# A change to a kernel

A Trainium2 kernel in Tile. Each change is traced through the code before it is run; then its result is given, and at the end why.

## The inputs

From the reference program:

~~~python
D_MODEL = 2048
BATCH = 1
SEQ = 256
DEPTH = 1
DEC_BATCH = 8
DEC_SEQ = 8
PAST_LEN = 2048
PAGE_SIZE = 128
N_META = 16
D_HALF = D_MODEL // 2
DK_A = 128
DV_A = 128
H_A = D_HALF // DV_A
H_B = 4
DV_B = D_HALF // H_B
DK_B = DV_B // 2
ALPHA_RANK = 16
GATE_TEMP = 16.0
D_MIX = H_A * DV_A + H_B * DV_B
D_FF = 5632
CHUNK = 64
EPS = 1e-6
PROJ_WIDTHS = (H_A * DK_A, H_A * DK_A, H_A * DV_A, H_A * DV_A,
               H_B * DK_B, H_B * DK_B, H_B * DV_B, H_B * DV_B, ALPHA_RANK)
D_IN_PROJ = sum(PROJ_WIDTHS)
SPLIT_IDX = [int(v) for v in np.cumsum(PROJ_WIDTHS)[:-1]]
kernel_name = "hymba_hgrn2_gla_macaron_step"
_drawn_inputs = setup_inputs
def setup_inputs(seed: int = 0) -> dict:
    key = jax.random.key(seed)
    ks = jax.random.split(key, 24)
    nrm = lambda k, shape, s: jax.random.normal(k, shape, jnp.float32) * s
    gain = lambda k, shape: 1.0 + nrm(k, shape, 0.02)
    return {
        "x_prompt": nrm(ks[0], (BATCH, SEQ, D_MODEL), 1.0),
        "x_sample": nrm(ks[1], (DEC_BATCH, DEC_SEQ, D_MODEL), 1.0),
        "state_hgrn": nrm(ks[2], (DEPTH, DEC_BATCH, H_A, DK_A, DV_A), 0.5),
        "state_gla": nrm(ks[3], (DEPTH, DEC_BATCH, H_B, DK_B, DV_B), 0.5),
        "meta_tokens": nrm(ks[4], (N_META, D_MODEL), 1.0),
        "lb_logits": nrm(ks[5], (DEPTH + 1, H_A * DK_A), 0.5),
        "ffn1_norm": gain(ks[6], (DEPTH, D_MODEL)),
        "w_ffn1_in": nrm(ks[7], (DEPTH, D_MODEL, 2 * D_FF), D_MODEL ** -0.5),
        "w_ffn1_out": nrm(ks[8], (DEPTH, D_FF, D_MODEL), D_FF ** -0.5),
        "mix_norm": gain(ks[9], (DEPTH, D_MODEL)),
        "w_in": nrm(ks[10], (DEPTH, D_MODEL, D_IN_PROJ), D_MODEL ** -0.5),
        "w_alpha_up": nrm(ks[11], (DEPTH, ALPHA_RANK, H_B * DK_B), ALPHA_RANK ** -0.5),
        "b_alpha": nrm(ks[12], (DEPTH, H_B * DK_B), 0.1),
        "gnorm_a": gain(ks[13], (DEPTH, H_A * DV_A)),
        "gnorm_b": gain(ks[14], (DEPTH, H_B * DV_B)),
        "w_out": nrm(ks[15], (DEPTH, D_MIX, D_MODEL), D_MIX ** -0.5),
        "ffn2_norm": gain(ks[16], (DEPTH, D_MODEL)),
        "w_ffn2_in": nrm(ks[17], (DEPTH, D_MODEL, 2 * D_FF), D_MODEL ** -0.5),
        "w_ffn2_out": nrm(ks[18], (DEPTH, D_FF, D_MODEL), D_FF ** -0.5),
        "final_norm": gain(ks[19], (D_MODEL,)),
    }
def setup_inputs(seed=0):
    import zlib
    import numpy as np
    out = dict(_drawn_inputs(seed))
    spreads = {}
    factors = {'ffn1_norm': 4.801,
     'gnorm_a': 7.553,
     'gnorm_b': 7.755,
     'ffn2_norm': 8.0,
     'final_norm': 2.907}
    for name, (base, spread) in spreads.items():
        noise = np.random.default_rng([zlib.crc32(name.encode()), seed]).standard_normal(out[name].shape)
        drawn = base * np.exp(spread * noise) if base else spread * noise
        out[name] = __import__('jax').numpy.asarray(drawn.astype(out[name].dtype))
    for name, factor in factors.items():
        out[name] = (out[name] * factor).astype(out[name].dtype)
    return out
~~~

## The kernel

This version passes the check below.

~~~python
from contextlib import ExitStack
import concourse.bass as bass
import concourse.tile as tile
from concourse import mybir
F32 = mybir.dt.float32
F32R = mybir.dt.float32r
AF = mybir.ActivationFunctionType
ALU = mybir.AluOpType
AX = mybir.AxisListType
PSUM = bass.MemoryType.PSUM
P = 128
D = 2048
KT = D // P
SEQ = 256
NB = 8
NS = 64
META = 16
NO = SEQ + NS
NT = NO + META
FF = 5632
FT = FF // P
FG = 4
FPG = FT // FG
HA = 8
HB = 4
EPS = 1e-6
QSCALE = 128 ** -0.5
GATE_TEMP = 16.0
LEVELS = (1, 2, 4, 8, 16)
UNIT = 1024
HEADS = [("a", 0), ("a", 1), ("b", 0), ("b", 1), ("b", 2), ("b", 3),
         ("a", 2), ("a", 3), ("a", 4), ("a", 5), ("a", 6), ("a", 7)]
def head_ktiles(kind, i):
    return [i] if kind == "a" else [HA + 2 * i, HA + 2 * i + 1]
WOUT_ORDER = [k for hd in HEADS for k in head_ktiles(*hd)]
PASSES = [WOUT_ORDER[4 * i:4 * i + 4] for i in range(4)]
C_ID = 0
C_MASK = 128
C_SEL = C_MASK + 192
C_NEGK = C_SEL + 32
C_NEGV = C_NEGK + 1
C_SEQ = C_NEGV + 1
C_ALL = C_SEQ + 4
V_N1, V_NM, V_N2, V_NF = 0, 16, 32, 48
V_GA = 64
V_GB = 72
V_LB = 80
V_BA = 96
V_ALL = 100
def hybrid_step(tc, xT, w1i, w1o, win, wal, wup, wou, w2i, w2o, vec, cst_in, s0a, s0b,
                y, spa, spb, ssa, ssb):
    nc = tc.nc
    ctx = ExitStack()
    with ctx:
        cst = ctx.enter_context(tc.tile_pool(name="cst", bufs=1))
        rawp = ctx.enter_context(tc.tile_pool(name="rawp", bufs=3))
        whp = ctx.enter_context(tc.tile_pool(name="whp", bufs=3))
        wlp = ctx.enter_context(tc.tile_pool(name="wlp", bufs=3))
        tmp = ctx.enter_context(tc.tile_pool(name="tmp", bufs=2))
        psm = ctx.enter_context(tc.tile_pool(name="psm", bufs=1, space=PSUM))
        h = cst.tile([P, KT, NT], F32, name="h")
        uh = cst.tile([P, KT, NT], F32R, name="uh")
        ul = cst.tile([P, KT, NT], F32R, name="ul")
        v = cst.tile([P, V_ALL], F32, name="v")
        con = cst.tile([P, C_ALL], F32, name="con")
        ones = cst.tile([P, 3, P], F32, name="ones")
        eps = cst.tile([P, 1], F32, name="eps")
        R = cst.tile([P, NT], F32, name="R")
        acc = cst.tile([P, NT], F32, name="acc")
        nc.sync.dma_start(v, vec)
        for k in range(KT):
            nc.sync.dma_start(h[:, k], xT[:, k])
        nc.gpsimd.memset(ones[:, 0], 1.0 / D)
        nc.gpsimd.memset(ones[:, 1], 1.0 / 128)
        nc.gpsimd.memset(ones[:, 2], 1.0 / 256)
        nc.gpsimd.memset(eps, EPS)
        def bank(tag, name, bufs):
            return psm.tile([P, 512], F32, tag=tag, name=name, bufs=bufs)
        def mmbank(name):
            return bank("mm", name, 3)
        def stage(src, cols, name):
            r = rawp.tile([P, UNIT], F32, tag="raw", name="r" + name)
            nc.sync.dma_start(r[:, :cols], src)
            a = whp.tile([P, UNIT], F32R, tag="wh", name="a" + name)
            nc.scalar.copy(a[:, :cols], r[:, :cols])
            b = wlp.tile([P, UNIT], F32R, tag="wl", name="b" + name)
            nc.vector.tensor_tensor(out=b[:, :cols], in0=r[:, :cols], in1=a[:, :cols].bitcast(F32),
                                    op=ALU.subtract)
            return a, b
        def mm3(ps, units, xs):
            n = len(xs)
            k = 0
            for a, b, j0, kt in units:
                for j in range(j0, j0 + kt):
                    s = slice(j * P, (j + 1) * P)
                    xh, xl = xs[k]
                    nc.tensor.matmul(ps, a[:, s], xh, start=(k == 0), stop=False)
                    nc.tensor.matmul(ps, a[:, s], xl, start=False, stop=False)
                    nc.tensor.matmul(ps, b[:, s], xh, start=False, stop=(k == n - 1))
                    k += 1
            assert k == n
        def proj(src, n, name):
            units = [(*stage(src[:, q * UNIT:(q + 1) * UNIT], UNIT, f"{name}_{q}"), 0, 8) for q in range(2)]
            ps = mmbank("p" + name)[:, :n]
            mm3(ps, units, [(uh[:, k, :n], ul[:, k, :n]) for k in range(KT)])
            return ps
        def split(dst_h, dst_l, src):
            nc.scalar.copy(dst_h, src)
            nc.vector.tensor_tensor(out=dst_l, in0=src, in1=dst_h.bitcast(F32), op=ALU.subtract)
        def sumsq(k, n):
            sq = tmp.tile([P, NT], F32, tag="t0", name="sq")
            nc.scalar.activation(sq[:, :n], h[:, k, :n], AF.Square)
            if k == 0:
                nc.vector.tensor_copy(acc[:, :n], sq[:, :n])
            else:
                nc.vector.tensor_tensor(out=acc[:, :n], in0=acc[:, :n], in1=sq[:, :n], op=ALU.add)
        def normsplit(k, n, voff):
            u = tmp.tile([P, NT], F32, tag="t1", name="u")
            nc.vector.tensor_scalar(u[:, :n], h[:, k, :n], v[:, voff + k:voff + k + 1], None, op0=ALU.mult)
            split(uh[:, k, :n], ul[:, k, :n], u[:, :n])
        def rsq(dst, src, n):
            t = tmp.tile([P, NT], F32, tag="t2", name="lnv")
            nc.scalar.activation(t[:, :n], src, AF.Ln, bias=eps)
            nc.scalar.activation(dst, t[:, :n], AF.Exp, scale=-0.5)
        def rstd(n):
            ps = mmbank("pr")[:, :n]
            nc.tensor.matmul(ps, ones[:, 0], acc[:, :n], start=True, stop=True)
            rsq(R[:, :n], ps, n)
        def ffn(tagn, wi, wo, n, after):
            with tc.tile_pool(name="hid" + tagn, bufs=2) as hidp:
                hid = {}
                def gin(g):
                    hh = hidp.tile([P, FPG, n], F32R, tag="hh", name="hh")
                    hl = hidp.tile([P, FPG, n], F32R, tag="hl", name="hl")
                    hid[g] = (hh, hl)
                    for j in range(FPG):
                        m = (g * FPG + j) * 2
                        pg = proj(wi[m], n, f"{tagn}g{m}")
                        pu = proj(wi[m + 1], n, f"{tagn}u{m}")
                        gs = tmp.tile([P, NT], F32, tag="t0", name="gs")[:, :n]
                        sg = tmp.tile([P, NT], F32, tag="t1", name="sg")[:, :n]
                        us = tmp.tile([P, NT], F32, tag="t2", name="us")[:, :n]
                        nc.vector.tensor_tensor(out=gs, in0=pg, in1=R[:, :n], op=ALU.mult)
                        nc.scalar.activation(sg, gs, AF.Sigmoid)
                        nc.vector.tensor_tensor(out=us, in0=pu, in1=R[:, :n], op=ALU.mult)
                        nc.vector.tensor_tensor(out=gs, in0=gs, in1=sg, op=ALU.mult)
                        nc.vector.tensor_tensor(out=us, in0=us, in1=gs, op=ALU.mult)
                        split(hh[:, j], hl[:, j], us)
                def gout(g):
                    hh, hl = hid[g]
                    for m in range(KT):
                        src = wo[g * KT + m]
                        units = [(*stage(src[:, :768], 768, f"{tagn}o{g}_{m}a"), 0, 6),
                                 (*stage(src[:, 768:], 640, f"{tagn}o{g}_{m}b"), 0, 5)]
                        ps = mmbank("po")[:, :n]
                        mm3(ps, units, [(hh[:, j], hl[:, j]) for j in range(FPG)])
                        nc.vector.scalar_tensor_tensor(out=h[:, m, :n], in0=ps, scalar=0.5, in1=h[:, m, :n],
                                                       op0=ALU.mult, op1=ALU.add)
                        if g == FG - 1:
                            after(m)
                for g in range(FG):
                    gin(g)
                    if g:
                        gout(g - 1)
                gout(FG - 1)
        def enter(voff, n):
            def f(k):
                normsplit(k, n, voff)
                sumsq(k, n)
            return f
        e1 = enter(V_N1, NT)
        for k in range(KT):
            e1(k)
        rstd(NT)
        nc.sync.dma_start(con, cst_in)
        ffn("f1", w1i, w1o, NT, enter(V_NM, NT))
        rstd(NT)
        with ExitStack() as mx:
            one = mx.enter_context(tc.tile_pool(name="mone", bufs=1))
            two = mx.enter_context(tc.tile_pool(name="mtwo", bufs=2))
            ident = con[:, C_ID:C_ID + P]
            lbt = one.tile([P, 5, HA], F32, name="lbt")
            l0 = v[:, V_LB:V_LB + HA]
            l1 = v[:, V_LB + HA:V_LB + 2 * HA]
            mxl, e0, e1_, lb, om = (lbt[:, i] for i in range(5))
            nc.vector.tensor_tensor(out=mxl, in0=l0, in1=l1, op=ALU.max)
            nc.vector.tensor_tensor(out=e0, in0=l0, in1=mxl, op=ALU.subtract)
            nc.vector.tensor_tensor(out=e1_, in0=l1, in1=mxl, op=ALU.subtract)
            nc.scalar.activation(e0, e0, AF.Exp)
            nc.scalar.activation(e1_, e1_, AF.Exp)
            nc.vector.tensor_tensor(out=e1_, in0=e0, in1=e1_, op=ALU.add)
            nc.vector.reciprocal(e1_, e1_)
            nc.vector.tensor_tensor(out=lb, in0=e0, in1=e1_, op=ALU.mult)
            nc.vector.tensor_scalar(om, lb, -1.0, 1.0, op0=ALU.mult, op1=ALU.add)
            at = [one.tile([P, 2, P], F32, name=f"at{i}") for i in range(2)]
            ats = [one.tile([NS, NS], F32, name=f"ats{i}") for i in range(2)]
            for t in at + ats:
                nc.gpsimd.memset(t, 0.0)
            wup_sb = one.tile([32, 512], F32, name="wup_sb")
            nc.sync.dma_start(wup_sb[0:16], wup)
            nc.sync.dma_start(wup_sb[16:32], wup)
            wal_r = rawp.tile([P, UNIT], F32, tag="raw", name="wal_r")[:, :256].rearrange("p (k c) -> p k c", k=KT)
            nc.sync.dma_start(wal_r, wal)
            wal_s = whp.tile([P, UNIT], F32R, tag="wh", name="wal_s")[:, :512].rearrange("p (k c) -> p k c", k=KT)
            nc.scalar.copy(wal_s[:, :, 0:16], wal_r)
            nc.vector.tensor_tensor(out=wal_s[:, :, 16:32], in0=wal_r, in1=wal_s[:, :, 0:16].bitcast(F32),
                                    op=ALU.subtract)
            pal = mmbank("pal")[0:32, :NT]
            for k in range(KT):
                nc.tensor.matmul(pal, wal_s[:, k], uh[:, k], start=(k == 0), stop=False)
                nc.tensor.matmul(pal, wal_s[:, k], ul[:, k], start=False, stop=(k == KT - 1))
            al = one.tile([32, NT], F32, name="al")
            nc.vector.tensor_tensor(out=al, in0=pal, in1=R[0:32], op=ALU.mult)
            def scbank(name):
                return bank("sc", name, 3)
            def chain(hd, q, k, g):
                def lev(name, n):
                    return one.tile([P, n], F32, tag=name, name=name,
                                    bufs=2 if name in ("Q128", "T8", "T128") else 1)
                q1 = lev("Q1", NO)
                nc.vector.tensor_tensor(out=q1, in0=q, in1=g[:, :NO], op=ALU.mult)
                Q = {0: q, 1: q1}
                K = {0: k, 1: k}
                T = {1: g}
                b = 1
                while b < 128:
                    nq = NO if b < 8 else SEQ
                    nk = NT if b < 16 else SEQ
                    qn = lev(f"Q{2 * b}", nq)
                    kn = lev(f"K{2 * b}", nk)
                    def halves(a, n, b=b):
                        w = a[:, :n].rearrange("p (c s t) -> p c s t", s=2, t=b)
                        return w[:, :, 0], w[:, :, 1]
                    ql, qr = halves(Q[b], nq)
                    dl, dr = halves(qn, nq)
                    Tb = T[b].rearrange("p (c s) -> p c s", s=2)
                    tl, tr = Tb[:, :, 0], Tb[:, :, 1]
                    cq, ck = nq // (2 * b), nk // (2 * b)
                    nc.vector.tensor_tensor(out=dr, in0=qr, op=ALU.mult,
                                            in1=tl[:, :cq].unsqueeze(2).broadcast_to([P, cq, b]))
                    nc.vector.tensor_copy(dl, ql)
                    kl, kr = halves(K[b], nk)
                    dl, dr = halves(kn, nk)
                    nc.vector.tensor_tensor(out=dl, in0=kl, op=ALU.mult,
                                            in1=tr[:, :ck].unsqueeze(2).broadcast_to([P, ck, b]))
                    nc.vector.tensor_copy(dr, kr)
                    nt = (NT if b < 4 else (NT if b == 4 else SEQ)) // (2 * b)
                    tn = lev(f"T{2 * b}", nt if nt % 2 == 0 else nt + 1)
                    nc.vector.tensor_tensor(out=tn[:, :nt], in0=tl[:, :nt], in1=tr[:, :nt], op=ALU.mult)
                    T[2 * b] = tn
                    Q[2 * b] = qn
                    K[2 * b] = kn
                    b *= 2
                return Q, K, T
            def scan(n, hd, Q, K, T, vs, gates, otiles):
                kind, hi = hd
                ndv = len(vs)
                dv = P * ndv
                A1 = scbank("A1")
                A2 = scbank("A2")
                lv = (0,) + LEVELS
                for i, b in enumerate(lv):
                    for c in range(2):
                        for g in range(4):
                            s = slice(128 * c + 32 * g, 128 * c + 32 * g + 32)
                            nc.tensor.matmul(A1[32 * g:32 * g + 32, 192 * c + 32 * i:192 * c + 32 * i + 32],
                                             K[b][:, s], Q[b][:, s], start=True, stop=True)
                for i, b in enumerate(lv[:4]):
                    for g in range(2):
                        s = slice(SEQ + 32 * g, SEQ + 32 * g + 32)
                        nc.tensor.matmul(A1[32 * g:32 * g + 32, 384 + 32 * i:384 + 32 * i + 32],
                                         K[b][:, s], Q[b][:, s], start=True, stop=True)
                for c in range(2):
                    for o in (0, 64):
                        ks = slice(128 * c + o, 128 * c + o + 32)
                        qs = slice(128 * c + o + 32, 128 * c + o + 64)
                        nc.tensor.matmul(A2[o:o + 32, 32 * c:32 * c + 32], K[32][:, ks], Q[32][:, qs],
                                         start=True, stop=True)
                for c in range(2):
                    nc.tensor.matmul(A2[0:64, 64 + 64 * c:128 + 64 * c], K[64][:, 128 * c:128 * c + 64],
                                     Q[64][:, 128 * c + 64:128 * c + 128], start=True, stop=True)
                A = at[n % 2]
                As = ats[n % 2]
                am = two.tile([P, 512], F32, tag="am", name="am", bufs=1)
                mk = con[:, C_MASK:C_MASK + 192]
                nc.vector.tensor_tensor(out=am[:, :384].rearrange("p (c m) -> p c m", c=2), op=ALU.mult,
                                        in0=A1[:, :384].rearrange("p (c m) -> p c m", c=2),
                                        in1=mk.unsqueeze(1).broadcast_to([P, 2, 192]))
                nc.vector.tensor_tensor(out=am[0:64, 384:], in0=A1[0:64, 384:], in1=mk[0:64, :128], op=ALU.mult)
                ac = two.tile([P, 2, 32], F32, tag="ac", name="ac", bufs=1)
                nc.vector.tensor_reduce(out=ac, in_=am[:, :384].rearrange("p (c l t) -> p c t l", c=2, l=6),
                                        axis=AX.X, op=ALU.add)
                for g in range(4):
                    r = slice(32 * g, 32 * g + 32)
                    nc.vector.tensor_copy(A[r, :, r], ac[r])
                for g in range(2):
                    r = slice(32 * g, 32 * g + 32)
                    nc.vector.tensor_reduce(out=As[r, r], in_=am[r, 384:].rearrange("p (l t) -> p t l", l=4),
                                            axis=AX.X, op=ALU.add)
                nc.scalar.copy(A[0:32, :, 32:64], A2[0:32, 0:64].rearrange("p (c t) -> p c t", c=2))
                nc.scalar.copy(A[64:96, :, 96:128], A2[64:96, 0:64].rearrange("p (c t) -> p c t", c=2))
                nc.scalar.copy(A[0:64, :, 64:128], A2[0:64, 64:192].rearrange("p (c t) -> p c t", c=2))
                yield
                ktok = two.tile([P, 3, P], F32, tag="ktok", name="ktok", bufs=1)
                vtok = two.tile([P, 3, 256], F32, tag="vtok", name="vtok", bufs=1)
                def totok(dst, srcs):
                    tp = scbank("tp")
                    for i, sr in enumerate(srcs):
                        w = sr.shape[-1]
                        nc.tensor.transpose(tp[:w, i * P:i * P + P], sr, ident)
                    nc.scalar.copy(dst[:, 0:2], tp[:, 0:256].rearrange("p (c k) -> p c k", c=2))
                    nc.scalar.copy(dst[0:80, 2], tp[0:80, 256:384])
                totok(ktok, [K[128][:, 0:128], K[128][:, 128:256], K[16][:, SEQ:NT]])
                for d in range(ndv):
                    totok(vtok[:, :, d * P:d * P + P], [vs[d][:, 0:128], vs[d][:, 128:256], vs[d][:, SEQ:NT]])
                def stacked(src, neg, tag):
                    rp = two.tile([P, 2, 4, 32], F32, tag="rp", name="rp", bufs=1)
                    nc.scalar.copy(rp, src[:, SEQ:NO].rearrange("p (w t) -> p w t", w=2).unsqueeze(2)
                                   .broadcast_to([P, 2, 4, 32]))
                    tp = scbank("tq")
                    for w in range(2):
                        nc.tensor.transpose(tp[:, w * P:w * P + P], rp[:, w].rearrange("p r t -> p (r t)"), ident)
                    hi_ = two.tile([P, 256], F32R, tag="hi_", name="hi_", bufs=1)
                    nc.scalar.copy(hi_, tp[:, :256])
                    o = two.tile([P, 256], F32R, tag=tag, name=tag, bufs=1)
                    nc.vector.scalar_tensor_tensor(out=o, in0=hi_.bitcast(F32), scalar=con[:, neg:neg + 1],
                                                   in1=tp[:, :256], op0=ALU.mult, op1=ALU.add)
                    return o
                kst = stacked(K[8], C_NEGK, "kst")
                vex = {}
                for d in range(ndv):
                    vst = stacked(vs[d], C_NEGV, "vst")
                    for w in range(2):
                        vx = two.tile([P, 4, P], F32R, tag="vx", name="vx", bufs=4)
                        for j in range(4):
                            nc.vector.tensor_scalar(vx[:, j], vst[:, w * P:w * P + P].bitcast(F32),
                                                    con[:, C_SEQ + j:C_SEQ + j + 1], None, op0=ALU.mult)
                        vex[w, d] = vx
                s0 = []
                if kind == "a":
                    st = two.tile([P, NB, P], F32, tag="s0", name="s0", bufs=3)
                    nc.sync.dma_start(st, s0a[hi])
                    s0 = [st[:, 0:4], st[:, 4:8]]
                else:
                    for w in range(2):
                        st = two.tile([P, 4, 256], F32, tag="s0", name="s0", bufs=3)
                        nc.sync.dma_start(st, s0b[hi, w])
                        s0.append(st)
                X = scbank("X")
                for w in range(2):
                    for g in range(4):
                        nc.tensor.matmul(X[32 * g:32 * g + 32, w * dv:w * dv + dv],
                                         Q[8][:, SEQ + 32 * w:SEQ + 32 * w + 32], s0[w][:, g], start=True, stop=True)
                xs = two.tile([P, 512], F32, tag="am", name="xs", bufs=1)
                nc.scalar.copy(xs[:, :2 * dv], X[:, :2 * dv])
                S = []
                for c, kk, vv in ((0, ktok[64:80, 2], vtok[64:80, 2, :dv]),
                                  (1, ktok[:, 0], vtok[:, 0, :dv]), (2, ktok[:, 1], vtok[:, 1, :dv])):
                    kv = scbank("kv")[:, :dv]
                    nc.tensor.matmul(kv, kk, vv, start=True, stop=True)
                    sn = two.tile([P, 256], F32, tag=f"S{c}", name=f"S{c}", bufs=1)[:, :dv]
                    if c == 0:
                        nc.scalar.copy(sn, kv)
                    else:
                        nc.vector.scalar_tensor_tensor(out=sn, in0=S[-1], scalar=T[128][:, c - 1:c], in1=kv,
                                                       op0=ALU.mult, op1=ALU.add)
                    S.append(sn)
                nc.sync.dma_start((spa if kind == "a" else spb)[:, hi], S[2])
                yield
                op = []
                for d in range(ndv):
                    o = bank("o", "o", 2)[:, :NO]
                    dd = slice(d * P, d * P + P)
                    for c in range(2):
                        r = slice(128 * c, 128 * c + 128)
                        nc.tensor.matmul(o[:, r], vtok[:, c, dd], A[:, c], start=True, stop=False)
                        nc.tensor.matmul(o[:, r], S[c][:, dd], Q[128][:, r], start=False, stop=True)
                    nc.tensor.matmul(o[:, SEQ:NO], vtok[0:64, 2, dd], As, start=True, stop=False)
                    for w in range(2):
                        nc.tensor.matmul(o[:, SEQ + 32 * w:SEQ + 32 * w + 32], xs[:, w * dv + d * P:w * dv + d * P + P],
                                         con[:, C_SEL:C_SEL + 32], start=False, stop=(w == 1))
                    op.append(o)
                sqs = []
                for d in range(ndv):
                    sq = tmp.tile([P, NO], F32, tag="osq", name="osq")
                    nc.scalar.activation(sq, op[d], AF.Square)
                    sqs.append(sq)
                for w in range(2):
                    for d in range(ndv):
                        pp = scbank("pp")
                        nc.tensor.matmul(pp, kst[:, w * P:w * P + P], vex[w, d].rearrange("p j v -> p (j v)"),
                                         start=True, stop=True)
                        for j in range(4):
                            sl = s0[w][:, j, d * P:d * P + P]
                            nc.vector.scalar_tensor_tensor(out=sl, in0=sl,
                                                           scalar=T[8][:, 32 + 4 * w + j:33 + 4 * w + j],
                                                           in1=pp[:, j * P:j * P + P], op0=ALU.mult, op1=ALU.add)
                if kind == "a":
                    nc.sync.dma_start(ssa[hi], st)
                else:
                    for w in range(2):
                        nc.sync.dma_start(ssb[hi, w], s0[w])
                yield
                pms = scbank("pms")[:, :NO]
                for d in range(ndv):
                    nc.tensor.matmul(pms, ones[:, ndv], sqs[d], start=(d == 0), stop=(d == ndv - 1))
                rs = tmp.tile([P, NT], F32, tag="t1", name="rs")[:, :NO]
                rsq(rs, pms, NO)
                for d in range(ndv):
                    on = tmp.tile([P, NT], F32, tag="t0", name="on")[:, :NO]
                    nc.vector.tensor_tensor(out=on, in0=op[d], in1=rs, op=ALU.mult)
                    kt = head_ktiles(kind, hi)[d]
                    nc.vector.scalar_tensor_tensor(out=on, in0=on, scalar=v[:, V_GA + kt:V_GA + kt + 1], in1=gates[d],
                                                   op0=ALU.mult, op1=ALU.mult)
                    oh, ol = otiles[d]
                    split(oh, ol, on)
                yield
            queue = []
            def advance():
                for _ in range(2 if len(queue) > 1 else 1):
                    if queue:
                        try:
                            next(queue[0])
                        except StopIteration:
                            queue.pop(0)
            mt = [0]
            def mtile(n, name):
                ps = proj(win[mt[0]], n, name)
                mt[0] += 1
                return ps
            otile = {}
            def gate(name):
                ps = mtile(NO, name)
                gs = tmp.tile([P, NT], F32, tag="t0", name="gsx")[:, :NO]
                sg = tmp.tile([P, NT], F32, tag="t1", name="sgx")[:, :NO]
                nc.vector.tensor_tensor(out=gs, in0=ps, in1=R[:, :NO], op=ALU.mult)
                nc.scalar.activation(sg, gs, AF.Sigmoid)
                return gs, sg
            def vtile(name, i):
                ps = mtile(NT, name)
                t = two.tile([P, NT], F32, tag=f"v{i}", name="vt", bufs=1)
                nc.vector.tensor_tensor(out=t, in0=ps, in1=R, op=ALU.mult)
                return t
            def gatetile(name, i):
                gs, sg = gate(name)
                t = two.tile([P, NO], F32, tag=f"g{i}", name="gt", bufs=2)
                nc.vector.tensor_tensor(out=t, in0=gs, in1=sg, op=ALU.mult)
                return t
            def head(n, hd):
                kind, hi = hd
                nm = f"{kind}{hi}"
                if kind == "a":
                    ps = mtile(NT, nm + "f")
                    advance()
                    q = one.tile([P, NO], F32, tag="Q0", name="q")
                    k = one.tile([P, NT], F32, tag="K0", name="k")
                    g = one.tile([P, NT], F32, tag="T1", name="g")
                    fs = tmp.tile([P, NT], F32, tag="t0", name="fs")
                    nc.vector.tensor_tensor(out=fs, in0=ps, in1=R, op=ALU.mult)
                    nc.scalar.activation(fs, fs, AF.Sigmoid)
                    nc.vector.tensor_scalar(g, fs, om[:, hi:hi + 1], lb[:, hi:hi + 1], op0=ALU.mult, op1=ALU.add)
                    nc.vector.tensor_scalar(k, g, -1.0, 1.0, op0=ALU.mult, op1=ALU.add)
                    gs, sg = gate(nm + "q")
                    advance()
                    nc.vector.scalar_tensor_tensor(out=q, in0=gs, scalar=QSCALE, in1=sg, op0=ALU.mult, op1=ALU.mult)
                else:
                    advance()
                    q = one.tile([P, NO], F32, tag="Q0", name="q")
                    k = one.tile([P, NT], F32, tag="K0", name="k")
                    g = one.tile([P, NT], F32, tag="T1", name="g")
                    pz = scbank("pz")[:, :NT]
                    nc.tensor.matmul(pz, wup_sb[:, hi * P:hi * P + P], al, start=True, stop=True)
                    yv = tmp.tile([P, NT], F32, tag="t0", name="yv")
                    nc.scalar.activation(yv, pz, AF.Identity, bias=v[:, V_BA + hi:V_BA + hi + 1])
                    ab = tmp.tile([P, NT], F32, tag="t1", name="ab")
                    nc.scalar.activation(ab, yv, AF.Abs)
                    nc.scalar.activation(ab, ab, AF.Exp, scale=-1.0)
                    nc.scalar.activation(ab, ab, AF.Ln, bias=1.0)
                    nc.vector.scalar_tensor_tensor(out=ab, in0=yv, scalar=0.0, in1=ab, op0=ALU.min, op1=ALU.subtract)
                    nc.scalar.activation(g, ab, AF.Exp, scale=1.0 / GATE_TEMP)
                    ps = mtile(NO, nm + "q")
                    nc.vector.scalar_tensor_tensor(out=q, in0=ps, scalar=QSCALE, in1=R[:, :NO], op0=ALU.mult,
                                                   op1=ALU.mult)
                    ps = mtile(NT, nm + "k")
                    advance()
                    nc.vector.tensor_tensor(out=k, in0=ps, in1=R, op=ALU.mult)
                QKT = chain(hd, q, k, g)
                vs = []
                for d in range(len(head_ktiles(*hd))):
                    vs.append(vtile(f"{nm}v{d}", d))
                    advance()
                gts = []
                for d in range(len(vs)):
                    gts.append(gatetile(f"{nm}g{d}", d))
                    advance()
                ots = []
                for kt in head_ktiles(*hd):
                    oh = two.tile([P, NO], F32R, tag="oh", name="oh", bufs=8)
                    ol = two.tile([P, NO], F32R, tag="ol", name="ol", bufs=8)
                    otile[kt] = (oh, ol)
                    ots.append((oh, ol))
                queue.append(scan(n, hd, *QKT, vs, gts, ots))
            def outpass(i, after=None):
                xs = [otile[kt] for kt in PASSES[i]]
                for m in range(0, KT, 2):
                    a, b = stage(wou[i, m // 2], UNIT, f"w{i}_{m}")
                    for j in range(2):
                        ps = mmbank("pw")[:, :NO]
                        mm3(ps, [(a, b, 4 * j, 4)], xs)
                        nc.vector.tensor_tensor(out=h[:, m + j, :NO], in0=h[:, m + j, :NO], in1=ps, op=ALU.add)
                        if after:
                            after(m + j)
                    if m % 4 == 2:
                        advance()
            for n, hd in enumerate(HEADS):
                head(n, hd)
                if n == 4:
                    outpass(0)
                if n == 6:
                    outpass(1)
            outpass(2)
            while queue:
                advance()
            outpass(3, enter(V_N2, NO))
        rstd(NO)
        ffn("f2", w2i, w2o, NO, lambda m: sumsq(m, NO))
        rstd(NO)
        for k in range(KT):
            yt = tmp.tile([P, NT], F32, tag="t0", name="yt")[:, :NO]
            nc.vector.scalar_tensor_tensor(out=yt, in0=h[:, k, :NO], scalar=v[:, V_NF + k:V_NF + k + 1],
                                           in1=R[:, :NO], op0=ALU.mult, op1=ALU.mult)
            nc.sync.dma_start(y[:, k], yt)
def _constants(np):
    c = np.zeros((P, C_ALL), np.float32)
    c[:, C_ID:C_ID + P] = np.eye(P, dtype=np.float32)
    s = np.arange(32)[:, None]
    t = np.arange(32)[None, :]
    ms = [(s == t)]
    for b in LEVELS:
        ms.append((s // (2 * b) == t // (2 * b)) & ((s // b) % 2 == 0) & ((t // b) % 2 == 1))
    c[:, C_MASK:C_MASK + 192] = np.tile(np.concatenate(ms, 1), (4, 1))
    r = np.arange(P)
    c[:, C_SEL:C_SEL + 32] = ((r[:, None] % 32 == t) & (t // 8 == r[:, None] // 32))
    c[:, C_NEGK] = -((r // 32) % 2)
    c[:, C_NEGV] = -(r // 64)
    for j in range(4):
        c[:, C_SEQ + j] = (r % 32) // 8 == j
    return c
def _win_tiles():
    o = {}
    at = 0
    for nm, n in (("qa", 8), ("fa", 8), ("ia", 8), ("ga", 8), ("qb", 4), ("kb", 4), ("vb", 8), ("rb", 8)):
        o[nm] = at
        at += n
    tl = []
    for kind, i in HEADS:
        if kind == "a":
            tl += [o["fa"] + i, o["qa"] + i, o["ia"] + i, o["ga"] + i]
        else:
            tl += [o["qb"] + i, o["kb"] + i, o["vb"] + 2 * i, o["vb"] + 2 * i + 1, o["rb"] + 2 * i, o["rb"] + 2 * i + 1]
    return tl
def kernel(**inputs):
    import numpy as np
    import concourse.bacc as bacc
    from concourse.bass_utils import run_bass_kernel_spmd
    g = {k: np.asarray(a) for k, a in inputs.items()}
    con = np.ascontiguousarray
    def col(a):
        return a.reshape(-1, P).T
    x = np.concatenate([g["x_prompt"].reshape(SEQ, D), g["x_sample"].reshape(NS, D), g["meta_tokens"]], 0)
    def ffn_in(w):
        return con(w.reshape(KT, P, 2, FT, P).transpose(3, 2, 1, 0, 4)).reshape(2 * FT, P, D)
    def ffn_out(w):
        return con(w.reshape(FG, FPG, P, KT, P).transpose(0, 3, 2, 1, 4)).reshape(FG * KT, P, FPG * P)
    w_in = g["w_in"].reshape(D, -1)
    main = w_in[:, :56 * P].reshape(KT, P, 56, P).transpose(2, 1, 0, 3)
    wou = g["w_out"].reshape(KT, P, KT // 2, 2, P)
    s0a = g["state_hgrn"].reshape(NB, HA, P, P).transpose(1, 2, 0, 3)
    s0b = g["state_gla"].reshape(2, 4, HB, P, 256).transpose(2, 0, 3, 1, 4)
    arrays = {
        "xT": con(x.T.reshape(KT, P, NT).transpose(1, 0, 2)),
        "w1i": ffn_in(g["w_ffn1_in"][0]),
        "w1o": ffn_out(g["w_ffn1_out"][0]),
        "win": con(main[_win_tiles()]).reshape(56, P, D),
        "wal": con(w_in[:, 56 * P:].reshape(KT, P, 16).transpose(1, 0, 2)),
        "wup": con(g["w_alpha_up"][0]),
        "wou": con(np.stack([wou[p] for p in PASSES]).transpose(0, 3, 2, 4, 1, 5)).reshape(4, 8, P, UNIT),
        "w2i": ffn_in(g["w_ffn2_in"][0]),
        "w2o": ffn_out(g["w_ffn2_out"][0]),
        "vec": con(np.concatenate([col(g["ffn1_norm"]), col(g["mix_norm"]), col(g["ffn2_norm"]), col(g["final_norm"]),
                                   col(g["gnorm_a"]), col(g["gnorm_b"]), col(g["lb_logits"]), col(g["b_alpha"])], 1)),
        "cst": _constants(np),
        "s0a": con(s0a).reshape(HA, P, NB, P),
        "s0b": con(s0b),
    }
    outs = {"y": (P, KT, NO), "spa": (P, HA, P), "spb": (P, HB, 256), "ssa": (HA, P, NB, P), "ssb": (HB, 2, P, 4, 256)}
    nc = bacc.Bacc("TRN2", target_bir_lowering=False, num_devices=1)
    args = [nc.dram_tensor("i_" + n, a.shape, mybir.dt.from_np(a.dtype), kind="ExternalInput").ap()
            for n, a in arrays.items()]
    args += [nc.dram_tensor("o_" + n, s, F32, kind="ExternalOutput").ap() for n, s in outs.items()]
    with tile.TileContext(nc) as tc:
        hybrid_step(tc, *args)
    res = run_bass_kernel_spmd(nc, [{"i_" + n: a for n, a in arrays.items()}], core_ids=[0]).results[0]
    yT = res["o_y"].transpose(2, 1, 0).reshape(NO, D)
    return (con(yT[:SEQ]).reshape(1, SEQ, D), con(yT[SEQ:]).reshape(NB, 8, D),
            con(res["o_spa"].transpose(1, 0, 2)).reshape(1, 1, HA, P, P),
            con(res["o_spb"].transpose(1, 0, 2)).reshape(1, 1, HB, P, 256),
            con(res["o_ssa"].transpose(2, 0, 1, 3)).reshape(1, NB, HA, P, P),
            con(res["o_ssb"].transpose(1, 3, 0, 2, 4)).reshape(1, NB, HB, P, 256))
~~~

## The check

Each version is built for the chip and then run in the instruction-level simulator with its race detector on. The run must end, and the outputs must be finite and agree with the reference within bounds. A version can fail by a data race, a semaphore race, a deadlock, NaN or inf, wrong values, a read of memory that it has not written, or a refusal by the build. The simulator fills memory that was never written with NaN and refuses most reads of bytes that still belong to an earlier tile. Tile gives a tile its slot at its first write; tiles of one tag take their slots in the order in which the code first writes them, while other ready work may be reordered; a deadlock over slots is found when the kernel is built. The race detector takes semaphore waits and drains, with what follows from them, as order. Queue order serves between TensorE's matmuls and transposes, except in the row-tile case below; on another engine it does not order a compute instruction's write after an earlier compute instruction's read, whatever the distance. It also counts as data races, when nothing orders them, two engines on one PSUM bank and 32-partition quadrant, reads included; two matmuls from different row tiles of one tiling mode into one bank and quadrant; and two Pool instructions in which different Q7 cores both read or both write the same 16 partitions, the cores being counted from each operand's start partition. A wait on an engine's compute instruction covers its earlier compute instructions. Most reads of SBUF or PSUM bytes last written under another tensor's name are refused, padding included.

## Change 1, to the kernel above

~~~diff
--- before.py
+++ after.py
@@ -33,7 +33,12 @@
 def head_ktiles(kind, i):
     return [i] if kind == "a" else [HA + 2 * i, HA + 2 * i + 1]
 WOUT_ORDER = [k for hd in HEADS for k in head_ktiles(*hd)]
-PASSES = [WOUT_ORDER[4 * i:4 * i + 4] for i in range(4)]
+PASSES = [WOUT_ORDER[a:b] for a, b in ((0, 4), (4, 8), (8, 11), (11, 16))]
+def pass_units(i):
+    n = len(PASSES[i])
+    per = UNIT // (n * P)
+    return [list(range(m, m + per)) for m in range(0, KT, per)]
+PASS_AT = [sum(len(p) for p in PASSES[:i]) * D * P for i in range(len(PASSES))]
 C_ID = 0
 C_MASK = 128
 C_SEL = C_MASK + 192
@@ -67,9 +72,6 @@
         eps = cst.tile([P, 1], F32, name="eps")
         R = cst.tile([P, NT], F32, name="R")
         acc = cst.tile([P, NT], F32, name="acc")
-        nc.sync.dma_start(v, vec)
-        for k in range(KT):
-            nc.sync.dma_start(h[:, k], xT[:, k])
         nc.gpsimd.memset(ones[:, 0], 1.0 / D)
         nc.gpsimd.memset(ones[:, 1], 1.0 / 128)
         nc.gpsimd.memset(ones[:, 2], 1.0 / 256)
@@ -78,6 +80,8 @@
             return psm.tile([P, 512], F32, tag=tag, name=name, bufs=bufs)
         def mmbank(name):
             return bank("mm", name, 3)
+        def scbank(name):
+            return bank("sc", name, 3)
         def stage(src, cols, name):
             r = rawp.tile([P, UNIT], F32, tag="raw", name="r" + name)
             nc.sync.dma_start(r[:, :cols], src)
@@ -87,46 +91,53 @@
             nc.vector.tensor_tensor(out=b[:, :cols], in0=r[:, :cols], in1=a[:, :cols].bitcast(F32),
                                     op=ALU.subtract)
             return a, b
-        def mm3(ps, units, xs):
+        def mm3(ps, units, xs, first=True, last=True):
             n = len(xs)
             k = 0
             for a, b, j0, kt in units:
                 for j in range(j0, j0 + kt):
                     s = slice(j * P, (j + 1) * P)
                     xh, xl = xs[k]
-                    nc.tensor.matmul(ps, a[:, s], xh, start=(k == 0), stop=False)
+                    nc.tensor.matmul(ps, a[:, s], xh, start=(first and k == 0), stop=False)
                     nc.tensor.matmul(ps, a[:, s], xl, start=False, stop=False)
-                    nc.tensor.matmul(ps, b[:, s], xh, start=False, stop=(k == n - 1))
+                    nc.tensor.matmul(ps, b[:, s], xh, start=False, stop=(last and k == n - 1))
                     k += 1
             assert k == n
+        def us(k0, k1, n):
+            return [(uh[:, k, :n], ul[:, k, :n]) for k in range(k0, k1)]
         def proj(src, n, name):
             units = [(*stage(src[:, q * UNIT:(q + 1) * UNIT], UNIT, f"{name}_{q}"), 0, 8) for q in range(2)]
             ps = mmbank("p" + name)[:, :n]
-            mm3(ps, units, [(uh[:, k, :n], ul[:, k, :n]) for k in range(KT)])
+            mm3(ps, units, us(0, KT, n))
             return ps
         def split(dst_h, dst_l, src):
             nc.scalar.copy(dst_h, src)
             nc.vector.tensor_tensor(out=dst_l, in0=src, in1=dst_h.bitcast(F32), op=ALU.subtract)
+        def square(k, n):
+            sq = tmp.tile([P, NT], F32, tag="t0", name="sq")[:, :n]
+            nc.scalar.activation(sq, h[:, k, :n], AF.Square)
+            return sq
         def sumsq(k, n):
-            sq = tmp.tile([P, NT], F32, tag="t0", name="sq")
-            nc.scalar.activation(sq[:, :n], h[:, k, :n], AF.Square)
+            sq = square(k, n)
             if k == 0:
-                nc.vector.tensor_copy(acc[:, :n], sq[:, :n])
+                nc.vector.tensor_copy(acc[:, :n], sq)
             else:
-                nc.vector.tensor_tensor(out=acc[:, :n], in0=acc[:, :n], in1=sq[:, :n], op=ALU.add)
+                nc.vector.tensor_tensor(out=acc[:, :n], in0=acc[:, :n], in1=sq, op=ALU.add)
         def normsplit(k, n, voff):
-            u = tmp.tile([P, NT], F32, tag="t1", name="u")
-            nc.vector.tensor_scalar(u[:, :n], h[:, k, :n], v[:, voff + k:voff + k + 1], None, op0=ALU.mult)
-            split(uh[:, k, :n], ul[:, k, :n], u[:, :n])
+            w = v[:, voff + k:voff + k + 1]
+            nc.scalar.activation(uh[:, k, :n], h[:, k, :n], AF.Identity, scale=w)
+            nc.vector.scalar_tensor_tensor(out=ul[:, k, :n], in0=h[:, k, :n], scalar=w,
+                                           in1=uh[:, k, :n].bitcast(F32), op0=ALU.mult, op1=ALU.subtract)
         def rsq(dst, src, n):
             t = tmp.tile([P, NT], F32, tag="t2", name="lnv")
+            tc.keep_in_program_order(nc.scalar.preload_act_table_set("natural_log_exp_and_others"))
             nc.scalar.activation(t[:, :n], src, AF.Ln, bias=eps)
             nc.scalar.activation(dst, t[:, :n], AF.Exp, scale=-0.5)
         def rstd(n):
             ps = mmbank("pr")[:, :n]
             nc.tensor.matmul(ps, ones[:, 0], acc[:, :n], start=True, stop=True)
             rsq(R[:, :n], ps, n)
-        def ffn(tagn, wi, wo, n, after):
+        def ffn(tagn, wi, wo, n, after, begin):
             with tc.tile_pool(name="hid" + tagn, bufs=2) as hidp:
                 hid = {}
                 def gin(g):
@@ -135,8 +146,13 @@
                     hid[g] = (hh, hl)
                     for j in range(FPG):
                         m = (g * FPG + j) * 2
-                        pg = proj(wi[m], n, f"{tagn}g{m}")
-                        pu = proj(wi[m + 1], n, f"{tagn}u{m}")
+                        if m in begun:
+                            pg, pu = begun[m]
+                        else:
+                            pg = proj(wi[m], n, f"{tagn}g{m}")
+                            if m == 0:
+                                rstd(n)
+                            pu = proj(wi[m + 1], n, f"{tagn}u{m}")
                         gs = tmp.tile([P, NT], F32, tag="t0", name="gs")[:, :n]
                         sg = tmp.tile([P, NT], F32, tag="t1", name="sg")[:, :n]
                         us = tmp.tile([P, NT], F32, tag="t2", name="us")[:, :n]
@@ -158,6 +174,7 @@
                                                        op0=ALU.mult, op1=ALU.add)
                         if g == FG - 1:
                             after(m)
+                begun = begin() if begin else {}
                 for g in range(FG):
                     gin(g)
                     if g:
@@ -168,13 +185,51 @@
                 normsplit(k, n, voff)
                 sumsq(k, n)
             return f
-        e1 = enter(V_N1, NT)
-        for k in range(KT):
-            e1(k)
-        rstd(NT)
-        nc.sync.dma_start(con, cst_in)
-        ffn("f1", w1i, w1o, NT, enter(V_NM, NT))
-        rstd(NT)
+        def begin():
+            nc.sync.dma_start(v, vec)
+            us0 = []
+            r = rawp.tile([P, UNIT], F32, tag="raw", name="rw0")
+            a = whp.tile([P, UNIT], F32R, tag="wh", name="aw0")
+            b = wlp.tile([P, UNIT], F32R, tag="wl", name="bw0")
+            H = KT // 2
+            ps = [(mmbank if i < 3 else scbank)(f"st{i}")[:, :NT] for i in range(4)]
+            for i in range(4):
+                ks = slice(2 * i, 2 * i + 2)
+                if i == 0:
+                    nc.sync.dma_start(h[:, 0], xT[:, 0])
+                c = slice(256 * i, 256 * i + 256)
+                nc.sync.dma_start(r[:, c], w1i[0][:, c])
+                if i == 0:
+                    nc.sync.dma_start(h[:, 1], xT[:, 1])
+                else:
+                    nc.sync.dma_start(h[:, ks], xT[:, ks])
+                for k in (2 * i, 2 * i + 1):
+                    normsplit(k, NT, V_N1)
+                    if k % 2 == 0:
+                        nc.scalar.copy(a[:, c], r[:, c])
+                        nc.vector.tensor_tensor(out=b[:, c], in0=r[:, c], in1=a[:, c].bitcast(F32), op=ALU.subtract)
+            mm3(ps[0], [(a, b, 0, H)], us(0, H, NT), last=False)
+            for i in range(1, 4):
+                un = stage(w1i[i][:, :UNIT], UNIT, f"w0{i}")
+                mm3(ps[i], [(*un, 0, H)], us(0, H, NT), last=False)
+                if i < 3:
+                    ks = slice(H + 4 * i - 4, H + 4 * i)
+                    nc.sync.dma_start(h[:, ks], xT[:, ks])
+                    for k in range(ks.start, ks.stop):
+                        normsplit(k, NT, V_N1)
+            for k in range(H):
+                sumsq(k, NT)
+            for i in range(4):
+                un = stage(w1i[i][:, UNIT:], UNIT, f"w1{i}")
+                mm3(ps[i], [(*un, 0, H)], us(H, KT, NT), first=False)
+                if i == 0:
+                    for k in range(H, KT):
+                        sumsq(k, NT)
+                if i == 1:
+                    rstd(NT)
+            nc.sync.dma_start(con, cst_in)
+            return {0: (ps[0], ps[1]), 2: (ps[2], ps[3])}
+        ffn("f1", w1i, w1o, NT, enter(V_NM, NT), begin)
         with ExitStack() as mx:
             one = mx.enter_context(tc.tile_pool(name="mone", bufs=1))
             two = mx.enter_context(tc.tile_pool(name="mtwo", bufs=2))
@@ -209,10 +264,9 @@
             for k in range(KT):
                 nc.tensor.matmul(pal, wal_s[:, k], uh[:, k], start=(k == 0), stop=False)
                 nc.tensor.matmul(pal, wal_s[:, k], ul[:, k], start=False, stop=(k == KT - 1))
+            rstd(NT)
             al = one.tile([32, NT], F32, name="al")
             nc.vector.tensor_tensor(out=al, in0=pal, in1=R[0:32], op=ALU.mult)
-            def scbank(name):
-                return bank("sc", name, 3)
             def chain(hd, q, k, g):
                 def lev(name, n):
                     return one.tile([P, n], F32, tag=name, name=name,
@@ -502,34 +556,53 @@
                 queue.append(scan(n, hd, *QKT, vs, gts, ots))
             def outpass(i, after=None):
                 xs = [otile[kt] for kt in PASSES[i]]
-                for m in range(0, KT, 2):
-                    a, b = stage(wou[i, m // 2], UNIT, f"w{i}_{m}")
-                    for j in range(2):
+                n = len(xs)
+                at = PASS_AT[i]
+                for ms in pass_units(i):
+                    cols = len(ms) * n * P
+                    a, b = stage(wou[at:at + P * cols].rearrange("(p c) -> p c", p=P), cols, f"w{i}_{ms[0]}")
+                    at += P * cols
+                    for j, m in enumerate(ms):
                         ps = mmbank("pw")[:, :NO]
-                        mm3(ps, [(a, b, 4 * j, 4)], xs)
-                        nc.vector.tensor_tensor(out=h[:, m + j, :NO], in0=h[:, m + j, :NO], in1=ps, op=ALU.add)
+                        mm3(ps, [(a, b, n * j, n)], xs)
+                        nc.vector.tensor_tensor(out=h[:, m, :NO], in0=h[:, m, :NO], in1=ps, op=ALU.add)
                         if after:
-                            after(m + j)
-                    if m % 4 == 2:
+                            after(m)
+                    if ms[-1] % 4 == 3:
                         advance()
             for n, hd in enumerate(HEADS):
                 head(n, hd)
                 if n == 4:
                     outpass(0)
-                if n == 6:
+                if n == 7:
                     outpass(1)
             outpass(2)
             while queue:
                 advance()
             outpass(3, enter(V_N2, NO))
-        rstd(NO)
-        ffn("f2", w2i, w2o, NO, lambda m: sumsq(m, NO))
-        rstd(NO)
-        for k in range(KT):
-            yt = tmp.tile([P, NT], F32, tag="t0", name="yt")[:, :NO]
-            nc.vector.scalar_tensor_tensor(out=yt, in0=h[:, k, :NO], scalar=v[:, V_NF + k:V_NF + k + 1],
-                                           in1=R[:, :NO], op0=ALU.mult, op1=ALU.mult)
-            nc.sync.dma_start(y[:, k], yt)
+        def leave(m):
+            if m < KT - 1:
+                sumsq(m, NO)
+            else:
+                last.append(square(m, NO))
+            nc.scalar.activation(h[:, m, :NO], h[:, m, :NO], AF.Identity, scale=v[:, V_NF + m:V_NF + m + 1])
+        last = []
+        ffn("f2", w2i, w2o, NO, leave, None)
+        tc.keep_in_program_order(nc.scalar.preload_act_table_set("natural_log_exp_and_others"))
+        ps = mmbank("pr")[:, :NO]
+        nc.tensor.matmul(ps, ones[:, 0], acc[:, :NO], start=True, stop=False)
+        nc.tensor.matmul(ps, ones[:, 0], last[0], start=False, stop=True)
+        pr = mmbank("prr")[:, :NO]
+        lnv = tmp.tile([P, NT], F32, tag="t2", name="lnv")[:, :NO]
+        nc.scalar.activation(lnv, ps, AF.Ln, bias=eps)
+        nc.scalar.activation(pr, lnv, AF.Exp, scale=-0.5)
+        nc.scalar.activation(R[:, :NO], lnv, AF.Exp, scale=-0.5)
+        for eng, r, k0, k1, step in ((nc.vector, pr, 0, 11, 2), (nc.gpsimd, R[:, :NO], 11, KT, 2)):
+            for k in range(k0, k1, step):
+                e = min(k + step, k1)
+                eng.tensor_tensor(out=h[:, k:e, :NO], in0=h[:, k:e, :NO], op=ALU.mult,
+                                  in1=r.unsqueeze(1).broadcast_to([P, e - k, NO]))
+                nc.sync.dma_start(y[:, k:e], h[:, k:e, :NO])
 def _constants(np):
     c = np.zeros((P, C_ALL), np.float32)
     c[:, C_ID:C_ID + P] = np.eye(P, dtype=np.float32)
@@ -574,7 +647,9 @@
         return con(w.reshape(FG, FPG, P, KT, P).transpose(0, 3, 2, 1, 4)).reshape(FG * KT, P, FPG * P)
     w_in = g["w_in"].reshape(D, -1)
     main = w_in[:, :56 * P].reshape(KT, P, 56, P).transpose(2, 1, 0, 3)
-    wou = g["w_out"].reshape(KT, P, KT // 2, 2, P)
+    wou = g["w_out"].reshape(KT, P, KT, P)
+    wou = np.concatenate([wou[PASSES[i]][:, :, ms].transpose(1, 2, 0, 3).ravel()
+                          for i in range(len(PASSES)) for ms in pass_units(i)])
     s0a = g["state_hgrn"].reshape(NB, HA, P, P).transpose(1, 2, 0, 3)
     s0b = g["state_gla"].reshape(2, 4, HB, P, 256).transpose(2, 0, 3, 1, 4)
     arrays = {
@@ -584,7 +659,7 @@
         "win": con(main[_win_tiles()]).reshape(56, P, D),
         "wal": con(w_in[:, 56 * P:].reshape(KT, P, 16).transpose(1, 0, 2)),
         "wup": con(g["w_alpha_up"][0]),
-        "wou": con(np.stack([wou[p] for p in PASSES]).transpose(0, 3, 2, 4, 1, 5)).reshape(4, 8, P, UNIT),
+        "wou": con(wou),
         "w2i": ffn_in(g["w_ffn2_in"][0]),
         "w2o": ffn_out(g["w_ffn2_out"][0]),
         "vec": con(np.concatenate([col(g["ffn1_norm"]), col(g["mix_norm"]), col(g["ffn2_norm"]), col(g["final_norm"]),
~~~

### Trace

1. Inventory, in diff order.
   - `PASSES` becomes 4, 4, 3, 5 k-tiles; `pass_units` and `PASS_AT` are new.
   - The loads of `v` and `h` leave the top of the kernel.
   - `scbank` moves up (tag "sc", 3 bufs).
   - `mm3` gains `first`/`last`; `us` and `square` are new.
   - `normsplit` loses its temporary.
   - `rsq` gains a table preload.
   - `ffn` gains `begin`, and calls `rstd` after the first `pg`.
   - `begin` streams the first four projections into `ps[0..3]` and calls `rstd(NT)`.
   - The mixer's `rstd` moves after `pal`.
   - `outpass` reads a flat `wou`; pass 1 moves to n == 7.
   - The tail scales `h` in place, with one half on gpsimd.
   - The host packs `wou` flat.

2. `PASSES` and the packing. Sizes are n = 4, 4, 3, 5, and `per = 1024 // (n*128)` gives 2, 2, 2, 1. All divide 16, so every m is covered. Columns per unit are 1024, 1024, 768, 640, all within `UNIT`. `PASS_AT` is 0, 4, 8, 11 times 2048*128. One pass advances by n*128*128*16 = n*D*P, which agrees. On the host, `wou[PASSES[i]][:, :, ms]` has axes (k, p, m, c), transposed to (p, m, k, c). The device reads slot `n*j + k` for the j-th m: the same layout.

3. Are the `oh`/`ol` tiles written before they are read, with `outpass(1)` moved?
   - The advances per outpass stay at four: `ms[-1] % 4 == 3` holds at 3, 7, 11, 15 for per = 2 and for per = 1.
   - After head 6 the queue is [s5 at 4, s6 at 0]. Head 7's first advance pops s5 and runs s6 to 1; three more bring it to 4.
   - `outpass(1)` reads k-tiles 10 to 13, from heads 3 and 4, long complete.
   - `outpass(2)` reads 14, 15, 2, from heads 5 and 6, complete.
   - `outpass(3)` follows the drained queue.
   - With 8 bufs, the 13th output tile (head 8) is first written in s8, traced after `outpass(1)` has read the fifth. The order holds.

4. Head 7 without the four advances before it: do single-buffer tags clash? `q`, `k`, `g` are written after its first advance, when s6 step 1 has read Q0 and K0. `chain` runs after the second advance, when s6 step 2 has read Q8, K8 and K16. `vtile` follows that as well, after `totok` and `stacked` read `vs`. Every reader precedes the new write in program order.

5. `normsplit`. The activation writes `uh` as F32R with a [P,1] scale; the vector op computes h*w minus `uh`. Both operands are in SBUF and `v` is loaded at the start of `begin`. ScalarE and VectorE both compute internally in FP32, so the residual is taken against the written `uh`, and nothing is lost.

6. `begin`, loads and splits. For i = 0: `h[:,0]`, w columns 0:256, `h[:,1]`; then k = 0 does normsplit and splits columns 0:256, k = 1 only normsplits. For i = 3: columns 768:1024, `h[:,6:8]`. Thus `a` and `b` are full over 1024 columns before `mm3(ps[0], ...)` with H = 8. In the next loop i = 1 loads `h[:,8:12]` and i = 2 loads `h[:,12:16]`. All 16 k-tiles are written before `us(H, KT, NT)`.

7. Accumulation across halves. The first half has start at k == 0 and no stop; the second has `first=False`. Each `ps[i]` is a separate 2 KiB bank, so another group's start cannot clear its bits, by the zero-region rule of the Trainium skill's "PSUM — Partial Sum Buffer" page. The sums would be right.

8. PSUM slots in `begin`: who holds the "mm" banks when `rstd(NT)` runs? The line is `ps = [(mmbank if i < 3 else scbank)(f"st{i}")[:, :NT] for i in range(4)]`.
   - i = 0, 1, 2 take tag "mm", and i = 3 takes "sc".
   - `bank("mm", name, 3)` gives three slots.
   - First writes: st0 at `mm3(ps[0], ..., last=False)`, st1 at i = 1, st2 at i = 2, st3 at i = 3 in "sc". After that loop all three mm slots are taken.

9. The fourth "mm" tile. In the last loop, at i == 1, `rstd(NT)` runs `ps = mmbank("pr")[:, :n]`, then `nc.tensor.matmul(ps, ones[:, 0], acc[:, :n], start=True, stop=True)`. That first write needs a slot, so one of st0, st1, st2 must be released. Could st0 be finished by then? Its matmuls end at i = 0 of this loop, but its reader is in `gin(0)`: `nc.vector.tensor_tensor(out=gs, in0=pg, in1=R[:, :n], op=ALU.mult)` with `pg, pu = begun[m]`. A release depends on all accessors, that one included.

10. Can that reader run first? It reads `R`. `R` is first written by `rsq(R[:, :n], ps, n)` inside this same `rstd`, whose Ln reads bank pr. The chain is: pr's matmul waits for a release; st0's release waits for the multiply; the multiply waits for `R`; `R` waits for Ln of pr; Ln waits for pr's matmul. st1 is read by `us = pu * R` and st2 by the j = 1 `pg * R`, so both need the same `R`. No slot of the tag frees without it. Reordering of ready work does not help, since none of these instructions is ready. The "sc" tag has two free banks and "o" has two, but pr is bound to "mm" by its tag.

11. The other moved `rstd` calls, for comparison. In f2, `pg` holds one mm slot and pr takes a second; earlier banks drain through their own readers. In the mixer, `pal` holds one and pr another. Only the call inside `begin` meets three live holders.

12. The tail. `ps` and `pr` take two mm banks. ScalarE writes F32 into PSUM `pr`, a 4-byte dtype. VectorE multiplies k 0 to 10 with one PSUM input. gpsimd reads `R` and `h` in SBUF only, for k 11 to 15, so it never touches PSUM. `last[0]` keeps a t0 slot and nothing requests t0 afterwards. `acc` holds m 0 to 14 and `last[0]` holds m 15: complete. The in-place scale of `h` follows the square of the same m.

13. `keep_in_program_order` and `preload_act_table_set` are builder calls whose bodies are not printed; the Trainium skill's "ScalarE: Activation LUTs" page names the set as holding both exp and ln, so the choice is consistent.

14. Weighing. Packing, queue timing and tail all close. The cycle of steps 9 and 10 is independent of schedule: four mm tiles must be live together in three slots, and the fourth produces the `R` that every reader of the other three needs. The build is expected to find it during slot allocation, before any simulation, so the forecast is a deadlock over PSUM slots.

Verdict before the run: it deadlocks (chance of passing: 3 in 100).

### Result

The version deadlocked.

~~~text
DeadlockException: Deadlock detected!
Tile pr_370 (needed by I-371, InstMatmult from kernel.py::138) is waiting for a slot of tag 'mm' of pool 'psm' (bufs=3); all of that tag's slots are held by st0_93, st1_94, st2_95.
Tile af1u4_1_528 (needed by I-529, InstTensorCopy from kernel.py::89) is waiting for a slot of tag 'wh' of pool 'whp' (bufs=3); all of that tag's slots are held by af1g4_0_461, af1g4_1_467, af1u4_0_522.
Tile rf1u6_0_652 (needed by I-653, InstDMACopy from kernel.py::87) is waiting for a slot of tag 'raw' of pool 'rawp' (bufs=3); all of that tag's slots are held by rf1g6_0_591, rf1g6_1_597, rf1u4_1_526.
If the tiles on a line above must be live at the same time, raise bufs= for their tag or give some of them another tag.
  line 676, in kernel: with tile.TileContext(nc) as tc:
~~~

## Trying a fix

Steps 9 and 10 found this fault: `pr_370` needs a fourth "mm" slot while `st0_93`, `st1_94` and `st2_95` hold all three. The "wh" and "raw" waits are likely its consequences. `rstd` needs a bank outside "mm"; "sc" has two free beside st3.

~~~diff
--- before.py
+++ after.py
@@ -135,5 +135,5 @@
             nc.scalar.activation(dst, t[:, :n], AF.Exp, scale=-0.5)
         def rstd(n):
-            ps = mmbank("pr")[:, :n]
+            ps = scbank("pr")[:, :n]
             nc.tensor.matmul(ps, ones[:, 0], acc[:, :n], start=True, stop=True)
             rsq(R[:, :n], ps, n)
~~~

With pr in "sc", Ln and Exp can write `R`, whose readers then release st0 to st3. No bank is added: 3 + 3 + 2 stays 8. The mixer calls `rstd` before any scan, and f2 calls it after the queue drains, so "sc" is available there too. The remaining risk is a fault the build had not reached, such as the table preloads or the gpsimd tail; no printed line shows one. Chance of passing: 86 in 100.

The patched version passed the check.

The pass confirms that pr in "sc" ends the wait and that no second fault lay behind it for the check; the patched version was not run on a chip. The patch cures the fault for the check and gives up no part of the change. It also moves the mixer's and f2's `rstd` to "sc", which the deadlock did not require; no run tested those moves alone.

## Why change 1 failed

The deciding rule is Tile's release rule: a tile's slot is freed only after all accessors of that tile, including readers traced later. A bank whose result those readers need therefore cannot wait for their slot. The message confirms the holders.

The earlier kernel also took pr from `mm`, but called `rstd` before `ffn` or after it, when no projection awaiting `R` held a bank of that tag.

On a chip. The build stops while the instructions are being ordered, so no program exists and nothing reaches a chip.

The trace in hindsight. Steps 8 to 10 decided it, and the run bears them out.

Step 1 is false in "with one half on gpsimd": the loop gives gpsimd k 11 to 15, five of sixteen k-tiles, as step 12 counts.

Step 13 rested on two builder calls whose bodies are not printed. The patched version keeps those calls and passes, so the check accepts them. It also passes with the repacked `wou`, the move of `outpass(1)` and the PSUM write of `pr` in the tail.

To carry over. When tiles of one tag are left with readers still to come, count the holders of that tag at each later request. If they fill its slots, check whether every holder's release depends, directly or through other tiles, on the tile that is requested. A finished accumulation does not free a bank: st0 and st1 were complete at the call of `rstd`, and still held their slots for readers that needed `R`.
